# A change to a kernel

A Trainium2 kernel in raw Bass. Each change is traced through the code before it is run; then its result is given, and at the end why.

## The inputs

From the reference program:

~~~python
D_MODEL = 1024
BATCH = 1
SEQ = 512
DEPTH = 2
GRID_W = 64
Q_BLOCK = 128
RET_CHUNK = 128
NORM_EPS = 1e-6
DIFF_HEADS = 4
DIFF_HEAD_DIM = 64
DIFF_V_DIM = 2 * DIFF_HEAD_DIM
DIFF_WIDTH = DIFF_HEADS * DIFF_V_DIM
PARTIAL_ROT_DIM = DIFF_HEAD_DIM // 4
PARTIAL_ROPE_THETA = 500000.0
RET_HEADS = 4
RET_KEY_DIM = 128
RET_VAL_DIM = 128
RET_WIDTH = RET_HEADS * RET_VAL_DIM
RET_ROPE_THETA = 10000.0
GQA_Q_HEADS = 8
GQA_KV_HEADS = 2
GQA_GROUP = GQA_Q_HEADS // GQA_KV_HEADS
GQA_HEAD_DIM = 64
GQA_WIDTH = GQA_Q_HEADS * GQA_HEAD_DIM
AXIAL_DIM = GQA_HEAD_DIM // 2
AXIAL_ROPE_THETA = 10000.0
N_BRANCHES = 3
BRANCH_WIDTH = 512
D_FF = 4 * D_MODEL
IN_COLS = 7424
CTX_LEN = 256
D_MIX = D_MODEL
F_GROUPS = 4
F_GROUP_DIM = 64
F_WIDTH = F_GROUPS * F_GROUP_DIM
MLA_HEADS = 8
QK_NOPE_DIM = 64
QK_ROPE_DIM = 32
V_HEAD_DIM = 64
MLA_WIDTH = MLA_HEADS * V_HEAD_DIM
Q_LORA_RANK = 256
KV_LORA_RANK = 128
CONV_WIDTH = D_MIX - F_WIDTH - MLA_WIDTH
CONV_KERNEL = 31
N_MOD = 6
EPS = 1e-6
def setup_inputs(seed=0):
    out = dict(first_inputs(seed))
    for name, value in second_inputs(seed + 1).items():
        if name != "x":
            out[name + "_2"] = value
    return out
def setup_inputs(seed=0):
    import zlib
    import numpy as np
    out = dict(_drawn_inputs(seed))
    spreads = {}
    factors = {'diff_q_norm': 5.298,
     'diff_k_norm': 5.998,
     'diff_subln': 5.267,
     'ret_group_norm': 7.385,
     'gqa_q_norm': 8.0,
     'gqa_k_norm': 8.0,
     'ctx_2': 8.0,
     'c_ctx_2': 3.646,
     'b_mod_2': 5.203,
     'norm1_g_2': 8.0,
     'q_norm_g_2': 8.0,
     'w_uq_2': 3.764,
     'kv_norm_g_2': 8.0,
     'b_dw_2': 33.455,
     'conv_ln_g_2': 8.0,
     'conv_ln_b_2': 39.998,
     'norm2_g_2': 3.433}
    for name, (base, spread) in spreads.items():
        noise = np.random.default_rng([zlib.crc32(name.encode()), seed]).standard_normal(out[name].shape)
        drawn = base * np.exp(spread * noise) if base else spread * noise
        out[name] = __import__('jax').numpy.asarray(drawn.astype(out[name].dtype))
    for name, factor in factors.items():
        out[name] = (out[name] * factor).astype(out[name].dtype)
    return out
~~~

## The kernel

This version passes the check below. Parts that the changes do not touch are left out, as marked.

~~~python
import math
from contextlib import ExitStack
import numpy as np
import concourse.bass as bass
from concourse import mybir
F32 = mybir.dt.float32
F32R = mybir.dt.float32r
ACT = mybir.ActivationFunctionType
ALU = mybir.AluOpType
AX = mybir.AxisListType
P = 128
SEQ = 512
CTX = 256
ALL = SEQ + CTX
D = 1024
KT = D // P
DEPTH = 2
GRID_W = 64
NORM_EPS = 1e-6
HEAD_EPS = 1e-5
DIFF_HEADS, RET_HEADS, GQA_KV = 4, 4, 2
DIFF_Q, DIFF_K, DIFF_V = 0, 512, 1024
RET_Q, RET_K, RET_V, RET_G = 1536, 2048, 2560, 3072
GQA_Q, GQA_K, GQA_V = 3584, 4096, 4224
GATES = 4352
BRANCHES = 3
QUARTERS = 4
RAW = 4
# ... lines 29 to 31 left out
ROW = {}
# ... lines 33 to 38 left out
    ROW[_name] = _at
# ... lines 40 to 42 left out
class Seq:
    def __init__(self):
        self.n = 0
    def __call__(self, count=1):
# ... lines 47 to 53 stand in the diff
                 layer=None, maps=None, n=None, norm=None, pair=None, part=None, qt=None, root=None, rope=None,
                 scale=None, score=None, slot=None, sq=None, t=None, table=None, tap=None, tile=None, tiles=None,
                 use=None, v=None, what=None):
        self.name, self.width = name, width
        self.aux, self.branch, self.chunk, self.column, self.columns, self.d = aux, branch, chunk, column, columns, d
        self.dst, self.gain, self.gate_reuse, self.h, self.hd, self.head = dst, gain, gate_reuse, h, hd, head
        self.index, self.jt, self.kind, self.last, self.layer, self.maps = index, jt, kind, last, layer, maps
        self.n, self.norm, self.pair, self.part, self.qt, self.root = n, norm, pair, part, qt, root
        self.rope, self.scale, self.score, self.slot, self.sq, self.t = rope, scale, score, slot, sq, t
        self.table, self.tap, self.tile, self.tiles, self.use, self.v = table, tap, tile, tiles, use, v
        self.what = what
# ... lines 65 to 69 left out
def head_schedule(layer, num):
    events, ends = [], []
    def put(at, name, **more):
        s = Step(name, **more)
        events.append((at, len(events), s))
        return s
    def project(use, columns, **more):
        n = len(ends)
        at, apart = (n, 2) if n < 2 else (PARTS * n, 1)
        whole = Step("project", use=use, columns=columns, layer=layer, **more)
        for i in range(PARTS - 1):
            put(at + apart * i, "part", index=i, head=whole)
        events.append((at + apart * (PARTS - 1), len(events), whole))
# ... lines 83 to 89 stand in the diff
            at = end + 1.5
            put(at, "head_norm", rope=r)
# ... lines 92 to 98 stand in the diff
    def finish(at, att, kind, h):
        if kind == "ret":
            mean = put(at + 2, "ret_mean", head=att)
            put(at + 2.3, "ret_centred", head=mean)
            put(at + 2.6, "ret_square", head=att).mean = mean
        final = put(at + 3.6, "final", head=att)
# ... lines 105 to 109 left out
    for use in ("k", 0, "v", 1, 2, 3):
# ... lines 111 to 120 left out
        hd = num["head"]()
        diffs.append(hd)
        for dst, column, name in (("q", DIFF_Q, "diff_q_norm"), ("k", DIFF_K, "diff_k_norm")):
# ... lines 124 to 127 left out
        hd = num["head"]()
        rets.append(hd)
        for dst, column, scale in (("q", RET_Q, 1.0), ("k", RET_K, P ** -0.5)):
# ... lines 131 to 134 left out
    order = [("gqa", j) for j in range(2)] + [("diff", h) for h in range(DIFF_HEADS)] + [("gqa", 2), ("gqa", 3)]
    for n, (kind, part) in enumerate(order):
        hd = diffs[part] if kind == "diff" else None
# ... lines 138 to 153 left out
        at = UNIT_START + UNIT_SPACE * unit + 1.05
        starts.append([at, at + 0.3, at + UNIT_SPACE, at + UNIT_SPACE + 0.3])
    for at in RET_SCORES:
        starts.append([at + 1.4 * t for t in range(4)])
    for h, places in enumerate(starts):
        at = places[0]
# ... lines 160 to 173 left out
    at = ends[-1]
# ... lines 175 to 181 left out
def number_steps(order, num, last):
    for s in order:
        name = s.name
        if name == "part" and s.index == 0:
# ... lines 186 to 192 stand in the diff
                s.earlier_turn, last["value_tile"] = last["value_turn"], s.tile
            if s.use == "swish":
                s.swish, s.earlier_tile = num["swish"](), last["swish_tile"]
                last["swish_tile"] = s.tile
        elif name == "head_norm":
# ... lines 198 to 209 stand in the diff
        elif name == "value_turn":
            s.turn, s.tile = num["turn"](), last["value_tile"]
            last["value_turn"] = s.turn
            s.free_after = -1 if s.hd is None else last.get(("attend", s.hd - 2), -1)
# ... lines 214 to 272 left out
            s.chunk, s.tile = num["chunk"](), num["tile"]()
# ... lines 274 to 284 left out
IN_FOURIER, IN_Q, IN_KV, IN_KR, IN_CONV, IN_GATE = 0, 256, 512, 576, 672, 928
# ... lines 286 to 289 left out
def mixer_schedule(last):
# ... lines 291 to 294 left out
    def chunk(use, column, slot=0):
# ... lines 296 to 306 left out
    order = [chunk("kv", IN_KV), Step("rank_square", norm=kv), chunk("kr", IN_KR), kv, chunk("q", IN_Q), Step("key_rotate"),
# ... lines 308 to 365 left out
def number_mixer(order, num, mark):
# ... lines 367 to 380 left out
        elif s.name in ("fourier_map", "conv_map"):
# ... lines 382 to 409 left out
            mark["row"], mark["row_tile", s.h] = s.ring, s.tile
# ... lines 411 to 420 left out
        elif s.name in ("mla_share", "mla_scale"):
# ... lines 422 to 428 left out
            mark["normed", s.what] = s.normed + s.tiles
# ... lines 430 to 438 left out
    return order
class Plan:
    def __init__(self):
        num = self.num = {k: Seq() for k in (
# ... lines 443 to 449 stand in the diff
            s = Step("layer", layer=layer)
            s.norm1 = self.norm(KT)
            s.heads = number_steps(head_schedule(layer, num), num, last)
            s.heads_split_end = num["split"].n
            s.out = self.linear(KT)
            s.norm2 = self.norm(KT)
            s.mlp = self.linear(2 * KT * QUARTERS)
            s.mlp.tile_m = num["mlp_tile"](KT * QUARTERS)
            self.layers.append(s)
        self.param_aux = num["aux"]()
        self.first_chunks, self.first_tiles = num["chunk"].n, num["tile"].n
# ... lines 461 to 471 left out
            s.mlp.tile_m = num["mlp_tile"](KT * QUARTERS)
            self.second.append(s)
        self.final = self.norm(KT, "mid", SEQ)
        for parts, after in ((self.layers, self.second[0].norm1), (self.second, self.final)):
# ... lines 476 to 479 left out
    def norm(self, tiles, bank="aux", width=SEQ):
        n = self.num
        return Step("norm", tiles=tiles, width=width, sq=n["sq"](tiles), aux=n[bank](), root=n["root"](), v=n["split"](tiles),
                    chunk=n["chunk"].n, tile=n["tile"].n, norm=n["norm"]())
# ... lines 484 to 486 left out
def constants():
    f = np.float32
    pos = np.arange(SEQ, dtype=f)
    def angles(p, dim, theta):
        inv = (f(theta) ** (-np.arange(0, dim, 2, dtype=f) / f(dim))).astype(f)
        return (p[:, None] * inv[None, :]).astype(f).astype(np.float64)
    def table(blocks):
        cos, sin = np.ones((P, SEQ)), np.zeros((P, SEQ))
        for at, ang in blocks:
            n = ang.shape[1]
            for half in range(2):
                cos[at + half * n:at + (half + 1) * n] = np.cos(ang).T
                sin[at + half * n:at + (half + 1) * n] = (2 * half - 1) * np.sin(ang).T
        return cos, sin
    partial = angles(pos, 16, 500000.0)
    ret = angles(pos, P, 10000.0)
# ... lines 503 to 509 stand in the diff
    x = np.arange(TOEPLITZ)[None, :] - (SEQ - P) - np.arange(P)[:, None]
    mask = np.kron(np.eye(2), np.ones((64, 1)))
    inv = (f(10000.0) ** (-np.arange(0, 16, 2, dtype=f) / f(16))).astype(f)
    ang = np.concatenate([np.floor(pos / GRID_W)[:, None] * inv, (pos % GRID_W)[:, None] * inv], axis=-1)
    ang = ang.astype(f).astype(np.float64)
    mcos, msin, mrot = np.ones((P, SEQ)), np.zeros((P, SEQ)), np.zeros((P, P))
    for half in range(2):
        mcos[64 + 16 * half:80 + 16 * half, :SEQ] = np.cos(ang).T
        msin[64 + 16 * half:80 + 16 * half, :SEQ] = (2 * half - 1) * np.sin(ang).T
    for j in range(16):
        mrot[80 + j, 64 + j] = 1.0
        mrot[64 + j, 80 + j] = 1.0
    w = 2 * np.pi * np.outer(np.arange(64), np.arange(64)) / 64
    features = np.concatenate([np.kron(np.eye(2), np.cos(w)), np.kron(np.eye(2), np.sin(w))], axis=1)
    w = 2 * np.pi * (np.outer(np.arange(SEQ), np.arange(SEQ)) % SEQ) / SEQ
    second = {"mla_ropes": np.stack([mcos, msin]).astype(f), "mats2": np.stack([np.ones((P, P)), mrot]).astype(f),
              "dft_features": features.astype(f), "dft_positions": np.stack([np.cos(w), -np.sin(w)]).astype(f)}
    return {**second, "ropes": ropes, "mats": mats, "lag": x.astype(f), "halves_mask": mask.astype(f)}
def build(nc, a, out):
    plan = Plan()
    ctx = ExitStack()
    with ctx:
        def sb(name, shape, dt=F32, scope=ctx):
            return scope.enter_context(nc.sbuf_tensor(name, shape, dt))
        def sem(name):
            return ctx.enter_context(nc.semaphore(name))
# ... lines 536 to 541 left out
        par = sb("par", [P, P])
# ... lines 543 to 566 left out
        root = sb("root", [P, 2, SEQ], scope=one_scope)
        rawb = sb("rawb", [P, 2, SEQ], scope=one_scope)
        vst = rawb
        ropes = sb("ropes", [P, 6, SEQ], scope=one_scope)
# ... lines 571 to 589 left out
        t1, t2 = turned[:, 0], turned[:, 1]
# ... lines 591 to 599 left out
        rotated = sb("rotated", [P, SEQ], scope=head_scope)
# ... lines 601 to 665 left out
        cu = sb("cu", [P, 2, CONV_IN])
        q2 = sb("q2", [P, 3, ALL])
        k2 = sb("k2", [P, 2, ALL])
# ... lines 669 to 674 stand in the diff
        TURNED, OUT = 4, 6
        raw_in = [sem(f"raw_in{r}") for r in range(RAW)]
        w_hi, w_split, chunk_done = sem("w_hi"), sem("w_split"), sem("chunk_done")
        half_in = sem("half_in")
        param_in, const_in, out_done = sem("param_in"), sem("const_in"), sem("out_done")
        x_in = [sem(f"x_in{half}") for half in range(2)]
        mats_in = sem("mats_in")
        pool_const, x_turned, h_in, par_turned, par_ready = (
            sem("pool_const"), sem("x_turned"), sem("h_in"), sem("par_turned"), sem("par_ready"))
        small_sums, small_exp, small_done = sem("small_sums"), sem("small_exp"), sem("small_done")
        bank_evac = [sem(f"bank_evac{b}") for b in range(2)]
        aux_free = [sem(f"aux_free{b}") for b in range(2)]
# ... lines 687 to 693 stand in the diff
        v_ready, hi_ready, lo_ready = sem("v_ready"), sem("hi_ready"), sem("lo_ready")
        pe_passed = sem("pe_passed")
# ... lines 696 to 706 left out
        mod_made, mod_kept, mod_turned = sem("mod_made"), sem("mod_kept"), sem("mod_turned")
# ... lines 708 to 730 left out
        def bank_done(eng, sems, n):
            eng.wait_ge(sems[n % 2], n // 2 + 1)
# ... lines 733 to 755 left out
        def _(sp):
            for half in range(2):
                cols = slice(D // 2 * half, D // 2 * (half + 1))
                sp.dma_start(xrow[:, :, cols], a["x"][0][:, cols].rearrange("(t p) d -> p t d", p=P)).then_inc(x_in[half], 16)
            def rows(name, view, at=0, width=P):
                n = view.shape[0]
                sp.dma_start(prow[ROW[name]:ROW[name] + n, at:at + width], view).then_inc(param_in, 16)
                return 1
            n = 0
            for name in ("attn_norm", "mlp_norm", "ret_group_norm", "norm1_g_2", "norm2_g_2", "q_norm_g_2",
                         "kv_norm_g_2", "b_dw_2", "conv_ln_g_2", "conv_ln_b_2", "diff_subln"):
                n += rows(name, a[name].rearrange("l (k p) -> (l k) p", p=P))
            for name in ("final_norm_g_2", "c_ctx_2"):
                n += rows(name, a[name].rearrange("(k p) -> k p", p=P))
            n += rows("c_2", a["c_2"][0].rearrange("(k p) -> k p", p=P))
            for name in ("diff_q_norm", "diff_k_norm", "gqa_q_norm", "gqa_k_norm"):
# ... lines 772 to 776 left out
            for l in range(DEPTH):
                for i, name in enumerate(("ret_decay_fwd", "ret_decay_bwd")):
                    at = (2 * l + i) * RET_HEADS
                    sp.dma_start(drow[0:1, at:at + RET_HEADS], a[name][l:l + 1]).then_inc(param_in, 16)
                    n += 1
            assert n == PARAM_DMAS
            def slot(chunk):
# ... lines 784 to 804 left out
            def mlp_chunks(first, w_in, w_out, w_mod=None, l=0):
                w1 = w_in.rearrange("(k p) c -> p k c", p=P)
                def quarter(q):
                    for half in range(2):
                        with sp.Fori(0, KT // RAW) as i:
                            for n in range(RAW):
# ... lines 811 to 814 left out
                                if half == 0:
                                    src = w1[:, :, bass.ds(P * KT * q + P * j, P)]
                                else:
                                    src = w_out[bass.ds(D * q, D), bass.ds(P * j, P)].rearrange("(k p) c -> p k c", p=P)
# ... lines 819 to 836 left out
            def tables():
                sp.dma_start(halves_mask[:, :], a["halves_mask"]).then_inc(const_in, 16)
                sp.dma_start(ropes[:, :, :], a["ropes"].rearrange("m p c -> p m c")).then_inc(const_in, 16)
                sp.dma_start(lag[:, :], a["lag"]).then_inc(const_in, 16)
            halves = 0
            for s in plan.layers:
                l = s.layer
                def half_chunk(chunk, dst, first, second):
                    nonlocal halves
                    r = slot(chunk)
                    view = dst(wraw[:, r, :])
                    sp.dma_start(view[0], first).then_inc(half_in, 16)
                    halves += 1
                    sp.wait_ge(half_in, 16 * halves)
# ... lines 851 to 868 stand in the diff
                    if step.name == "part" and step.index == 0:
                        whole = step.head
# ... lines 871 to 903 left out
            for s in plan.second:
# ... lines 905 to 915 left out
                def rotation(step):
                    bank_done(sp, bank_evac, step.source)
                    for to, start in ((64, 80), (80, 64)):
                        sp.dma_start(sq2[to:to + 16, 1, 0:SEQ], sq2[start:start + 16, 0, 0:SEQ]).then_inc(mla_rot_in, 16)
# ... lines 920 to 938 left out
        def _(pool):
            pool.memset(ones_row[:, :], 1.0).then_inc(pool_const, 1)
            pool.memset(ident[:, :], 0.0).then_inc(pool_const, 1)
            pool.wait_ge(pool_const, 2)
# ... lines 943 to 948 stand in the diff
            pool.memset(k2[QK:QK + 1, :, :], 1.0).then_inc(second_const, 1)
        @block.tensor
        def _(pe):
            def chunk_product(bank, slot, width, tile, x_hi, x_lo, ks, part=None, split=None, ready=None):
                whs = whi[:, slot].rearrange("p (k c) -> p k c", c=width)[:, :, tile * P:(tile + 1) * P]
                wls = wlo[:, slot].rearrange("p (k c) -> p k c", c=width)[:, :, tile * P:(tile + 1) * P]
                n = len(ks)
                for i, k in enumerate(ks):
                    if part is not None and i not in part:
                        continue
                    if split is not None:
                        pe.wait_ge(lo_ready, split + k + 1)
# ... lines 961 to 966 left out
            def pair_product(outs, chunks, x_hi, x_lo, width, split):
                parts = [[w[:, chunk % RAW].rearrange("p (k c) -> p k c", c=P) for w in (whi, wlo)] for chunk in chunks]
                for k in range(KT):
                    pe.wait_ge(lo_ready, split + k + 1)
# ... lines 971 to 980 left out
            pe.wait_ge(pool_const, 3)
# ... lines 982 to 998 left out
            pe.wait_ge(param_in, 16 * PARAM_DMAS)
# ... lines 1000 to 1003 left out
            pe.sem_inc(norm_summed, 1)
            def small_products():
                pe.wait_ge(small_sums, 1)
                pe.matmul(ps[:, SCORE + 1, 0:4], mats[:, 1, :], small[:, 16:20], start=True, stop=True)\
                    .then_inc(par_turned, 1)
            def norm(n):
# ... lines 1010 to 1035 left out
            def mod_turn(group):
# ... lines 1037 to 1039 left out
                last.then_inc(mod_turned, 1)
# ... lines 1041 to 1060 left out
            for s in plan.layers:
# ... lines 1062 to 1155 left out
                with pe.Fori(0, KT // RAW) as i:
                    for b in range(RAW):
# ... lines 1158 to 1160 left out
                        chunk_product(ps[:, tile % 2], chunk % RAW, P, 0, ghi, glo, range(KT),
                                      split=s.heads_split_end - KT if b == 0 else None).then_inc(chunk_done, 1)
# ... lines 1163 to 1558 left out
        def _(act):
# ... lines 1560 to 1573 left out
            table = ["exp"]
# ... lines 1575 to 1586 left out
            def root_of(n_root, aux, count, eps, use):
                if n_root >= 2:
                    act.wait_ge(*root_uses[n_root - 2])
                root_uses[n_root] = use
                r = root[:, n_root % 2]
                act.activation(r, ps[:, AUX + aux % 2], ACT.Ln, scale=1.0 / count, bias=eps).then_inc(aux_free[aux % 2], 1)
                bank_done(act, aux_free, aux)
                act.activation(r, r, ACT.Exp, scale=-0.5).then_inc(rstd_ready, 1)
            def squares(n, first, chunk, dst, src, width):
                def tile_square(i, b):
                    tile, slot = first + b, (n.sq + b) % 2
# ... lines 1598 to 1613 left out
            def part_squares(n, turn, dst, src, cut, width):
                def tile_square(j, lo, hi):
                    slot = (n.sq + j) % 2
# ... lines 1617 to 1660 left out
            def wide_norm_in_parts(n, shift):
# ... lines 1662 to 1665 left out
                act.activation(root2[:, 0:SEQ], mid[:, 0:SEQ], ACT.Ln, scale=1.0 / D, bias=NORM_EPS).then_inc(early_log, 1)
# ... lines 1667 to 1669 left out
                for j in range(KT):
# ... lines 1671 to 1675 left out
                    if j == 4:
                        act.wait_ge(norm_summed, n.norm + 1)
# ... lines 1678 to 1703 left out
            def norm(n, between=None):
                act.wait_ge(norm_summed, n.norm + 1)
# ... lines 1706 to 1714 left out
            for s in plan.layers:
# ... lines 1716 to 1719 left out
                if s.layer == 0:
# ... lines 1721 to 1723 left out
                    act.activation(small[:, 20:24], ps[:, SCORE + 1, 0:4], ACT.Exp).then_inc(small_exp, 1)
                for step in s.heads:
                    if step.name == "hi":
                        hi_after(s.norm1.chunk + step.index)
                    elif step.name == "project":
                        act.wait_ge(chunk_done, step.chunk + 1)
                        bank = ps[:, step.tile % 2]
                        if step.use in ("normed", "plain"):
# ... lines 1732 to 1735 left out
                            buffer_wait(act, rope_done, r.n)
# ... lines 1737 to 1739 left out
                        elif step.use == "value":
                            if step.earlier_turn >= 0:
                                act.wait_ge(turn_done, step.earlier_turn + 1)
                            act.activation(vT[:, :], bank, ACT.Copy).then_inc(bank_evac[step.tile % 2], 1)
                        else:
                            if step.earlier_tile >= 0:
                                bank_done(act, bank_evac, step.earlier_tile)
                            sigmoid(gateb[:, step.hd % 2], bank).then_inc(swish_ready, 1)
                    elif step.name == "branch":
                        hi_after(step.chunk)
                    elif step.name == "head_root":
# ... lines 1751 to 1757 stand in the diff
                        if s_.free_after >= 0:
                            act.wait_ge(attended, s_.free_after + 1)
                        act.activation(gv[:, :, :] if s_.hd is None else vb[:, s_.hd % 2],
# ... lines 1761 to 1765 left out
                    elif step.name == "softmax":
                        exp_and_log()
                        sc = step.score
                        if step.earlier_turn >= 0:
                            act.wait_ge(turn_done, step.earlier_turn + 1)
# ... lines 1771 to 1775 left out
                    elif step.name == "turned":
                        act.wait_ge(turn_done, step.head.turn + 1)
                        if step.free_after >= 0:
                            act.wait_ge(attended, step.free_after + 1)
                        dst = gw[step.index] if step.score.kind == "gqa" else wT
                        act.activation(dst[:, :, P * step.score.qt:P * (step.score.qt + 1)],
                                       ps[:, TURN].rearrange("p (t q) -> p t q", t=4), ACT.Copy).then_inc(turn_evac, 1)
                    elif step.name == "attended":
                        att = step.head
                        act.wait_ge(attended, att.att + 1)
                        if att.kind == "gqa":
                            act.activation(bhi[:, BRANCH_TILES["gqa"][att.h]], ps[:, ATT], ACT.Copy).then_inc(gqa_hi, 1)
# ... lines 1788 to 1823 left out
                for j in range(KT):
                    tile = s.out.tile + j
                    act.wait_ge(bank_evac[tile % 2], tile // 2 + 1)
                    gain = ROW["mlp_norm"] + KT * s.layer + j
                    act.activation(uhi[:, j], h[:, j], ACT.Copy, scale=par[:, gain:gain + 1]).then_inc(hi_ready, 1)
# ... lines 1829 to 1831 left out
                act.wait_ge(norm_summed, s.norm2.norm + 1)
# ... lines 1833 to 1836 left out
                def up(q):
                    act.wait_ge(chunk_done, 2 * KT * q + s.mlp.chunk)
                    act.sem_inc(act_passed, 1)
                    with act.Fori(0, KT // RAW) as i:
                        for b in range(RAW):
# ... lines 1842 to 1846 left out
                            act.sem_inc(act_passed, 1)
# ... lines 1848 to 1883 left out
            for s in plan.second:
# ... lines 1885 to 1889 left out
                for step in s.mixer:
                    name, w = step.name, step.width
                    if name == "in":
                        act.wait_ge(chunk_done, step.chunk + 1)
                        src = ring(step.tile)
# ... lines 1895 to 1906 left out
                        else:
                            dst = {"fourier": zf[:, step.slot], "q": cq[:, step.slot], "kv": ckv, "kr": vst2[:, 1]}[step.use]
# ... lines 1909 to 1962 left out
                    elif name == "mla_turned":
# ... lines 1964 to 1967 left out
                        dst = wTx[:, step.index] if step.kind == "main" else wTc[:, :, :].rearrange("p k q -> p (k q)")
                        act.activation(dst, bank, ACT.Exp).then_inc(turned_free[step.turned % 2], 1)
                    elif name == "mla_out":
# ... lines 1971 to 1973 left out
                        src = ps[:, OUT:OUT + 2, :].rearrange("p b c -> p (b c)")
# ... lines 1975 to 2019 left out
                act.wait_ge(norm_summed, s.norm2.norm + 1)
                wide_root(s.norm2.root, mid[:, 0:s.width], (mid_evac, s.norm2.aux + 1), D, NORM_EPS,
                          (m_lo, s.mlp.tile_m + KT * QUARTERS))
                def wide_up(q):
                    act.wait_ge(chunk_done, 2 * KT * q + s.mlp.chunk)
                    act.sem_inc(act_passed, 1)
                    with act.Fori(0, KT // RAW) as i:
                        for b in range(RAW):
# ... lines 2028 to 2034 left out
                            act.wait_ge(m_relu, KT * q + RAW * i + (KT * QUARTERS * l + b + 1))
                            act.activation(m, m, ACT.Square).then_inc(m_square, 1)
                            act.wait_ge(m_square, tile + 1)
                            act.sem_inc(act_passed, 1)
# ... lines 2039 to 2052 left out
            def half_tile(j, half):
                lo, hi = CTX * half, CTX * (half + 1)
                act.wait_ge(final_added, 2 * half + j - KT + 3)
                act.activation(sq2[:, (plan.final.sq + j) % 2, lo:hi], hh[:, j, lo:hi], ACT.Square).then_inc(final_squared, 1)
                gain_of(j, lo, hi)
            def half_root(half):
                r = token_root[:, 2 * half:2 * half + 2]
                act.wait_ge(final_summed, half + 1)
                act.activation(r, half_sums(half)[:, 0:4:2], ACT.Ln, scale=1.0 / D, bias=NORM_EPS).then_inc(final_log, 1)
# ... lines 2062 to 2067 left out
            for j in range(KT - 2):
                chunk, tile = s.mlp.chunk + s.mlp.tiles - KT + j, s.mlp.tile + s.mlp.tiles - KT + j
                act.wait_ge(bank_evac[tile % 2], tile // 2 + 1)
                act.wait_ge(sq_used, plan.final.sq + j - 1)
                act.activation(sq2[:, (plan.final.sq + j) % 2, 0:SEQ], hh[:, j, 0:SEQ], ACT.Square).then_inc(sq_ready, 1)
# ... lines 2073 to 2076 left out
            act.wait_ge(sq_used, plan.final.sq + KT - 2)
# ... lines 2078 to 2086 left out
        def _(dve):
            dve.sem_inc(m_lo, 2)
            links = [0]
            def link(ins):
                links[0] += 1
                ins.then_inc(dve_linked, 1)
                dve.wait_ge(dve_linked, links[0])
            dve.sem_inc(mod_kept, MOD_GROUP)
# ... lines 2095 to 2098 left out
            def small_parameters():
                dve.wait_ge(par_ready, 1)
                dve.wait_ge(const_in, 16 * CONST_DMAS)
                for l in range(DEPTH):
# ... lines 2103 to 2106 left out
                    if l == 0:
                        link(ins)
                ins.then_inc(small_sums, 1)
                dve.wait_ge(small_exp, 1)
                link(dve.tensor_scalar(decays[:, :], small[:, 0:16], -1.0, None, ALU.mult))
                for name, factor in (("diff_q_norm", 64 ** -0.5), ("gqa_q_norm", 64 ** -0.5)):
                    c = par[:, ROW[name]:ROW[name] + DEPTH]
                    link(dve.tensor_scalar(c, c, factor, None, ALU.mult))
                dve.wait_ge(small_exp, 2)
                for l in range(DEPTH):
                    init = 0.8 - 0.6 * math.exp(-0.3 * l)
                    c = par[:, ROW["diff_subln"] + l:ROW["diff_subln"] + l + 1]
# ... lines 2119 to 2124 stand in the diff
                link(dve.memset(silu_parts[:, :, :], 0.0))
                dve.tensor_tensor(silu_parts[:, :, 0:2], silu[:, :, :], c, ALU.mult).then_inc(silu_ready, 1)
            def weight_lo(chunk, turn=0):
# ... lines 2128 to 2135 left out
            def inverse_root(n_root):
                dve.wait_ge(rstd_ready, n_root + 1)
            def rest(n, dst, hi, v=None):
                dve.wait_ge(hi_ready, n + 1)
                dve.tensor_tensor(dst, vst[:, n % 2] if v is None else v, hi.bitcast(F32), ALU.subtract).then_inc(lo_ready, 1)
# ... lines 2141 to 2147 left out
            def sum_square(n, total, squared, i, b, width):
                slot = (n.sq + b) % 2
# ... lines 2150 to 2152 left out
                dve.tensor_tensor(total, total, squared[:, slot, 0:width], ALU.add).then_inc(sq_used, 1)
            def add_tile(n, j, last=False):
                hj = h[:, bass.ds(j, 1), :]
                to = hh[:, bass.ds(j, 1), 0:SEQ] if last else hj
                dve.tensor_tensor(to, hj, ps[:, n % 2:n % 2 + 1], ALU.add).then_inc(bank_evac[n % 2], 1)
# ... lines 2158 to 2167 left out
            def norm_in_halves(n, gain, finish):
                dve.wait_ge(early_root, 1)
                for lo, made, rounded, split, before in ((0, early_v, early_hi, early_lo, 0),
                                                         (CTX, v_ready, hi_ready, lo_ready, n.v)):
                    hi = lo + CTX
                    def rest(j):
                        dve.wait_ge(rounded, before + j + 1)
                        dve.tensor_tensor(ulo[:, j, lo:hi], vst[:, (n.v + j) % 2, lo:hi], uhi[:, j, lo:hi].bitcast(F32),
                                          ALU.subtract).then_inc(split, 1)
                    if lo:
                        inverse_root(n.root)
                    for j in range(KT):
                        if j >= 2:
                            dve.wait_ge(split, before + j - 1)
# ... lines 2182 to 2188 left out
            def norm(n, gain):
# ... lines 2190 to 2197 left out
            def modulation(l):
                bias = par_mod[:, MOD_COLS * l:MOD_COLS * (l + 1)].unsqueeze(2).broadcast_to([P, MOD_COLS, 2])
                link(dve.tensor_tensor(mod[:, l], mod[:, l], bias, ALU.add))
                for i, name in enumerate(("norm1_g_2", "norm2_g_2")):
                    at = KT * (1 + 3 * i)
# ... lines 2203 to 2208 stand in the diff
                    n, before = s.norm1, plan.layers[l - 1]
                    def finish(j):
                        if j == 1:
# ... lines 2212 to 2221 left out
                for step in s.heads:
                    if step.name == "lo":
                        lo_before(s.norm1.chunk + step.index)
                    elif step.name == "project" and step.use == "swish":
                        dve.wait_ge(swish_ready, step.swish + 1)
                        dve.tensor_tensor(gateb[:, step.hd % 2], gateb[:, step.hd % 2], ps[:, step.tile % 2], ALU.mult)\
# ... lines 2228 to 2254 stand in the diff
                        link(dve.tensor_scalar(dlag, lag[:, :], 0.0, small[:, b:b + 1], ALU.min, ALU.mult))
                        if step.units >= 0:
                            for unit in (step.units - 2, step.units - 1):
                                bank_done(dve, score_free, unit)
                        link(dve.tensor_scalar(decay[:, :], lag[:, :], 0.0, decays[:, f:f + 1], ALU.max, ALU.mult))
                        dve.tensor_tensor(decay[:, :], decay[:, :], dlag, ALU.add).then_inc(decay_sum, 1)
                        dve.wait_ge(decay_sum, step.n + 1)
                    elif step.name == "peak":
                        sc = step.score
                        for u in range(sc.unit, sc.unit + 2):
                            dve.wait_ge(score_done, u + 1)
                            dve.tensor_reduce(negmax[:, u % 4:u % 4 + 1], ps[:, SCORE + u % 2], axis=AX.X, op=ALU.max,
                                              negate=True).then_inc(max_ready, 1)
                    elif step.name == "ret_weigh":
# ... lines 2269 to 2273 left out
                        dve.wait_ge(score_done, sc.unit + 1)
# ... lines 2275 to 2294 left out
                    elif step.name == "attended" and step.head.kind == "gqa":
                        tile = BRANCH_TILES["gqa"][step.head.h]
                        dve.wait_ge(gqa_hi, step.head.gqa + 1)
                        dve.tensor_tensor(blo[:, tile], ps[:, ATT], bhi[:, tile].bitcast(F32), ALU.subtract)\
                            .then_inc(att_free, 1)
                    elif step.name == "ret_centred":
                        mean = step.head
                        dve.wait_ge(mean_done, mean.mean + 1)
                        dve.scalar_tensor_tensor(fo[:, :], ps[:, AUX + mean.aux % 2], -1.0 / P, fo[:, :], ALU.mult,
                                                 ALU.add)\
                            .then_inc(aux_free[mean.aux % 2], 1)
# ... lines 2306 to 2324 left out
                    elif step.name == "gate":
# ... lines 2326 to 2328 left out
                        dst = acc[:, step.t] if step.index == 0 else mst[:, step.t]
# ... lines 2330 to 2342 left out
                for j in range(KT):
                    lo_before(s.out.chunk + j)
                    dve.wait_ge(chunk_done, s.out.chunk + j + 1)
                    tile, gain = s.out.tile + j, ROW["mlp_norm"] + KT * l + j
# ... lines 2347 to 2352 left out
                def mods(b, l, group):
# ... lines 2354 to 2358 left out
                    elif b == RAW - 1:
                        dve.wait_ge(mod_turned, made + 1)
                        parts = ps[:, ATT, 0:MOD_GROUP * P].rearrange("p (c s x) -> p c x s", c=MOD_GROUP, x=32)
                        dve.tensor_reduce(mod[:, l, bass.ds(MOD_GROUP * group, MOD_GROUP), :], parts[:, :, 0:2, :],
                                          axis=AX.X, op=ALU.add)
                def quarter(q, n=None):
# ... lines 2365 to 2377 left out
                    if n is plan.second[0].norm1:
                        dve.wait_ge(context_squared, 2)
                        dve.tensor_reduce(root2[:, SEQ:ALL], crow[:, :, :].rearrange("p t (k c) -> p c (t k)", c=CTX),
                                          axis=AX.X, op=ALU.add)
# ... lines 2382 to 2473 left out
            def add_tile(s, n, j, which):
                for v, (lo, hi) in enumerate(pieces(s.width)):
                    hj = hh[:, bass.ds(j, 1), lo:hi]
                    gate = mod[:, s.layer, bass.ds(KT * which + j, 1), v:v + 1]
                    last = dve.scalar_tensor_tensor(hj, ring(n)[:, lo:hi].unsqueeze(1), gate, hj, ALU.mult, ALU.add)
                last.then_inc(bank_evac[n % 2], 1)
            for s in plan.second:
# ... lines 2481 to 2489 left out
                for step in s.mixer:
# ... lines 2491 to 2565 left out
                    elif name == "tap":
# ... lines 2567 to 2575 left out
                        else:
                            dve.wait_ge(dve_linked, last_tap)
                            ins = dve.scalar_tensor_tensor(total, x, g, total, ALU.mult, ALU.add)
# ... lines 2579 to 2623 left out
                dve.sem_inc(v_ready, KT)
# ... lines 2625 to 2688 left out
            half_added(KT - 1, 0)
            half_added(KT - 2, 1)
            rows_out(1, 2)
            half_added(KT - 1, 1)
            rows_out(3, 3)
# ... lines 2694 to 2705 stand in the diff
                                   kind="ExternalInput").ap()
    out = nc.dram_tensor("out", (1, SEQ, D), F32, kind="ExternalOutput").ap()
    build(nc, aps, out)
    return run_bass_kernel_spmd(nc, [arrays], core_ids=[0]).results[0]["out"]
~~~

## The check

Each version is built for the chip and then run in the instruction-level simulator with its race detector on. The run must end, and the outputs must be finite and agree with the reference within bounds. A version can fail by a data race, a semaphore race, a deadlock, NaN or inf, wrong values, a read of memory that it has not written, or a refusal by the build. The simulator fills memory that was never written with NaN and refuses most reads of bytes that still belong to an earlier tile.

## Change 1, to the kernel above

~~~diff
--- before.py
+++ after.py
@@ -47,7 +47,7 @@
         self.n += count
         return self.n - count
 SWAPS = [[(at + n * (1 - half), at + n * half, n) for at in starts for half in range(2)]
-         for starts, n in (((0, 64), 8), ((0,), 64), ((0, 32, 64, 96), 16))]
+         for starts, n in (((0, 64), 8), ((0,), 64), ((0, 64), 32))]
 class Step:
     def __init__(self, name, width=0, aux=None, branch=None, chunk=None, column=None, columns=None, d=None, dst=None,
                  gain=None, gate_reuse=None, h=None, hd=None, head=None, index=None, jt=None, kind=None, last=None,
@@ -83,7 +83,9 @@
         ends.append(at + apart * (PARTS - 1) + 1)
         return ends[-1]
     def rope(dst, slot, table, hd=None, gain=None):
-        return Step("rope", dst=dst, slot=slot, table=table, hd=hd, gain=gain)
+        r = Step("rope", dst=dst, slot=slot, table=table, hd=hd, gain=gain)
+        r.normed = gain is not None
+        return r
     def turn_about(end, r):
         at = end + 0.5
         if r.gain is not None:
@@ -92,7 +94,9 @@
             put(at + 0.4, "head_root", rope=r)
             put(at + 0.9, "head_scale", rope=r)
             at += 2
-        put(at + (1.4 if r.gain is not None else 1.6), "roped", rope=r)
+        if not r.normed:
+            at += 1.6
+        put(at, "roped", rope=r)
     def value(end, kind, hd=None):
         s = put(end + 1.5, "value_turn", kind=kind, hd=hd)
         put(end + 1.9, "value_turned", head=s)
@@ -186,7 +190,7 @@
             s.head.chunk, s.head.tile = num["chunk"](), num["tile"]()
         elif name == "project":
             if s.use in ("normed", "plain"):
-                s.rope.n, s.rope.tile, s.rope.normed = num["rope"](), s.tile, s.use == "normed"
+                s.rope.n, s.rope.tile = num["rope"](), s.tile
             if s.use == "normed":
                 s.rope.sq = num["sq"]()
             if s.use == "value":
@@ -198,12 +202,11 @@
             s.rope.sum_aux = num["aux"]()
         elif name == "head_root":
             s.rope.root = num["root"]()
-        elif name == "head_scale":
-            s.rope.norm = num["normed"]()
         elif name == "roped":
             r = s.rope
             r.rot = num["rot"]()
-            r.rot_in = num["swap"](len(SWAPS[r.table])) + len(SWAPS[r.table])
+            r.swap = num["swap"]()
+            r.rot_in = num["rot_in"](len(SWAPS[r.table])) + len(SWAPS[r.table])
             r.free_after = 0 if r.hd is None else last.get(("scored", r.hd - 2), 0)
             place = (r.dst, r.slot) if r.hd is None else r.hd
             last["ropes", place] = r.rot + 1
@@ -443,7 +446,7 @@
             "max head chunk tile rope sq value swish aux root normed rot turn decay unit pair w attend final_sq "
             "conv_in conv_done conv_normed ring y key_rope mla_rope mla_peak mla_column mla_row query_round key_round mla_turned mla_att mla_out mid "
             "rank_normed "
-            "gqa swap mean split final gate norm norm_tile mlp_tile residual x_turn").split()}
+            "gqa swap rot_in mean split final gate norm norm_tile mlp_tile residual x_turn").split()}
         last = {"value_turn": -1, "swish_tile": -1, "final": -1}
         self.layers = []
         for layer in range(DEPTH):
@@ -503,7 +506,7 @@
     row = angles(np.floor(pos / GRID_W), 32, 10000.0)
     col = angles(pos % GRID_W, 32, 10000.0)
     tables = [table([(0, partial), (64, partial)]), table([(0, ret)]),
-              table([(0, row), (32, col), (64, row), (96, col)])]
+              table([(0, np.concatenate([row, col], axis=1)), (64, np.concatenate([row, col], axis=1))])]
     ropes = np.stack([t[i] for t in tables for i in range(2)]).astype(f)
     halves = np.kron(np.eye(2), np.ones((64, 64)))
     mats = np.stack([halves, np.ones((P, P))]).astype(f)
@@ -669,6 +672,7 @@
         columns = sb("columns", [P, CSUM + 6])
         negmax2 = sb("negmax2", [P, 2, 6])
         shifts = sb("shifts", [P, 2, 2])
+        gain_swapped = sb("gain_swapped", [P, 4 * DEPTH])
         token_root = sb("token_root", [P, 4])
         ps = ctx.enter_context(nc.psum_tensor("ps", [P, 8, 512], F32))
         AUX, SCORE, TURN, ATT = 2, 4, 6, 7
@@ -687,7 +691,8 @@
         score_free = [sem(f"score_free{b}") for b in range(2)]
         turn_evac, att_free = sem("turn_evac"), sem("att_free")
         sq_ready, sq_used, rstd_ready, qn_ready = sem("sq_ready"), sem("sq_used"), sem("rstd_ready"), sem("qn_ready")
-        rot_in, rope_done, turn_done, score_done = sem("rot_in"), sem("rope_done"), sem("turn_done"), sem("score_done")
+        rot_in, rotated_clear, gains_in = sem("rot_in"), sem("rotated_clear"), sem("gains_in")
+        rot_done, rope_done, turn_done, score_done = sem("rot_done"), sem("rope_done"), sem("turn_done"), sem("score_done")
         max_ready, weights_ready, attended = sem("max_ready"), sem("weights_ready"), sem("attended")
         swish_ready, decay_sum, decay_ready = sem("swish_ready"), sem("decay_sum"), sem("decay_ready")
         fsq_ready, fsq_used, mean_done, gqa_hi = sem("fsq_ready"), sem("fsq_used"), sem("mean_done"), sem("gqa_hi")
@@ -851,18 +856,19 @@
                     sp.dma_start(view[1], second).then_inc(raw_in[r], 16)
                 ropes_of = {step.chunk: step.rope for step in s.heads if step.name == "project" and step.rope}
                 def rotations(chunk):
-                    if chunk == s.norm1.chunk + 1:
-                        rotation(chunk - 1)
-                    if chunk > s.norm1.chunk and chunk in ropes_of:
-                        rotation(chunk)
-                def rotation(chunk):
+                    if chunk not in ropes_of:
+                        return
                     r = ropes_of[chunk]
-                    if r.normed:
-                        sp.wait_ge(qn_ready, r.norm + 1)
-                    else:
-                        bank_done(sp, bank_evac, r.tile)
-                    if r.rot:
-                        sp.wait_ge(rope_done, r.rot)
+                    bank_done(sp, bank_evac, r.tile)
+                    sp.wait_ge(rope_done, r.rot)
+                    sp.wait_ge(rotated_clear, l + 1)
+                    if r.swap == 0:
+                        sp.wait_ge(small_done, 1)
+                        sp.wait_ge(pool_const, 4)
+                        for at, name, swaps in ((2 * DEPTH, "gqa_q_norm", SWAPS[2]), (0, "diff_q_norm", SWAPS[0])):
+                            for to, start, n in swaps:
+                                sp.dma_start(gain_swapped[to:to + n, at:at + 2 * DEPTH],
+                                             par[start:start + n, ROW[name]:ROW[name] + 2 * DEPTH]).then_inc(gains_in, 16)
                     for to, start, n in SWAPS[r.table]:
                         sp.dma_start(rotated[to:to + n, :], rawb[start:start + n, r.n % 2, :]).then_inc(rot_in, 16)
                 for step in s.heads:
@@ -943,6 +949,10 @@
             pool.affine_select(out=ident[:, :], in_=ident[:, :], compare_op=ALU.not_equal, fill=1.0, base=0,
                                pattern=[[-1, P]], channel_multiplier=1).then_inc(pool_const, 1)
             pool.wait_ge(pool_const, 3)
+            pool.memset(gain_swapped[:, :], 0.0).then_inc(pool_const, 1)
+            pool.memset(rotated[:, :], 0.0).then_inc(rotated_clear, 1)
+            pool.wait_ge(mod_turned, 2 * KT // RAW * QUARTERS)
+            pool.memset(rotated[:, :], 0.0).then_inc(rotated_clear, 1)
             pool.wait_ge(mod_turned, 2 * KT // RAW * QUARTERS * DEPTH)
             pool.memset(columns[:, :], 0.0).then_inc(second_const, 1)
             pool.wait_ge(second_const, 1)
@@ -1751,7 +1761,7 @@
                         exp_and_log()
                         r = step.rope
                         act.wait_ge(sq_used, r.sq + 1)
-                        root_of(r.root, r.sum_aux, 64, NORM_EPS, (qn_ready, r.norm + 1))
+                        root_of(r.root, r.sum_aux, 64, NORM_EPS, (rope_done, r.rot + 1))
                     elif step.name == "value_turned":
                         s_ = step.head
                         act.wait_ge(turn_done, s_.turn + 1)
@@ -2119,6 +2129,7 @@
                     link(dve.tensor_scalar(c, c, 1.0 - init, None, ALU.mult))
                     link(dve.scalar_tensor_tensor(neg_lam[:, l:l + 1], small[:, 21 + 2 * l:22 + 2 * l], -init,
                                                   small[:, 20 + 2 * l:21 + 2 * l], ALU.add, ALU.subtract))
+                dve.sem_inc(small_done, 1)
             def silu_of_conditions():
                 dve.wait_ge(silu_sig_ready, 1)
                 c = par[:, ROW["c_2"]:ROW["c_2"] + 2 * KT].rearrange("p (v k) -> p k v", v=2)
@@ -2203,6 +2214,7 @@
                     g = par[:, ROW[name] + KT * l:ROW[name] + KT * (l + 1)].unsqueeze(2).broadcast_to([P, KT, 2])
                     link(dve.scalar_tensor_tensor(modgain[:, l, i], mod[:, l, at:at + KT, :], 1.0, g, ALU.add, ALU.mult))
             dve.wait_ge(par_ready, 1)
+            dve_gains = 16 * (len(SWAPS[0]) + len(SWAPS[2]))
             for s in plan.layers:
                 l = s.layer
                 if l:
@@ -2228,27 +2240,35 @@
                             .then_inc(bank_evac[step.tile % 2], 1)
                     elif step.name == "head_scale":
                         r = step.rope
-                        inverse_root(r.root)
                         bank_done(dve, bank_evac, r.tile)
-                        dve.scalar_tensor_tensor(rawb[:, r.n % 2], rawb[:, r.n % 2], par[:, r.gain:r.gain + 1],
-                                                 root[:, r.root % 2], ALU.mult, ALU.mult).then_inc(qn_ready, 1)
+                        dve.wait_ge(rot_in, 16 * r.rot_in)
+                        dve.wait_ge(gains_in, dve_gains)
+                        src, swapped = rawb[:, r.n % 2], r.gain - ROW["diff_q_norm"]
+                        dve.scalar_tensor_tensor(src, src, par[:, r.gain:r.gain + 1], ropes[:, 2 * r.table], ALU.mult,
+                                                 ALU.mult)
+                        link(dve.scalar_tensor_tensor(rotated[:, :], rotated[:, :], gain_swapped[:, swapped:swapped + 1],
+                                                      ropes[:, 2 * r.table + 1], ALU.mult, ALU.mult))
                     elif step.name == "roped":
                         r = step.rope
+                        src = rawb[:, r.n % 2]
                         if r.normed:
-                            dve.wait_ge(qn_ready, r.norm + 1)
+                            link(dve.tensor_tensor(t1, src, rotated[:, :], ALU.add))
+                            inverse_root(r.root)
                         else:
                             bank_done(dve, bank_evac, r.tile)
-                        src = rawb[:, r.n % 2]
-                        link(dve.tensor_tensor(t1, src, ropes[:, 2 * r.table], ALU.mult))
-                        dve.wait_ge(rot_in, 16 * r.rot_in)
-                        link(dve.tensor_tensor(t2, rotated[:, :], ropes[:, 2 * r.table + 1], ALU.mult))
+                            link(dve.tensor_tensor(t1, src, ropes[:, 2 * r.table], ALU.mult))
+                            dve.wait_ge(rot_in, 16 * r.rot_in)
+                            link(dve.tensor_tensor(t2, rotated[:, :], ropes[:, 2 * r.table + 1], ALU.mult))
                         if r.free_after:
                             dve.wait_ge(score_done, r.free_after)
                         if r.hd is None:
                             dst = gq[:, r.slot] if r.dst == "gq" else gk[:, :]
                         else:
                             dst = qb[:, r.hd % 2] if r.dst == "q" else kb[:, r.hd % 2]
-                        dve.tensor_tensor(dst, t1, t2, ALU.add).then_inc(rope_done, 1)
+                        if r.normed:
+                            dve.tensor_tensor(dst, t1, root[:, r.root % 2], ALU.mult).then_inc(rope_done, 1)
+                        else:
+                            dve.tensor_tensor(dst, t1, t2, ALU.add).then_inc(rope_done, 1)
                         dve.wait_ge(rope_done, r.rot + 1)
                     elif step.name == "decay":
                         f, b = (4 * l + 0) * 2 + step.h, (4 * l + 2) * 2 + step.h
@@ -2694,12 +2714,19 @@
 SECOND_DMAS = 5
 PARAM_DMAS = 11 + 2 + 1 + 8 + 4 + 4
 CONST_DMAS = 3
+def axes_apart(x):
+    shape = x.shape[:-1]
+    return np.swapaxes(x.reshape(*shape, -1, 2, 2, 16), -3, -2).reshape(x.shape)
 def kernel(**inputs):
     import concourse.bacc as bacc
     from concourse.bass_utils import run_bass_kernel_spmd
     nc = bacc.Bacc("TRN2", target_bir_lowering=False, num_devices=1, dynamic_dma_scratch_size=1024)
     arrays, aps = {}, {}
     for name, value in {**inputs, **constants()}.items():
+        if name == "w_in":
+            value = np.concatenate([value[:, :, :GQA_Q], axes_apart(value[:, :, GQA_Q:GQA_V]), value[:, :, GQA_V:]], axis=2)
+        elif name in ("gqa_q_norm", "gqa_k_norm"):
+            value = axes_apart(value)
         value = np.ascontiguousarray(value)
         arrays[f"in_{name}"] = value
         aps[name] = nc.dram_tensor(f"in_{name}", value.shape, mybir.dt.from_np(value.dtype),
~~~

### Trace

1. Hunks in order.
 - `SWAPS[2]` goes from four blocks of 16 to two blocks of 32. The count goes from eight DMAs to four.
 - `rope` sets `normed` from `gain`.
 - `turn_about` puts a normed `roped` at `at` instead of `at + 1.4`.
 - `number_steps` drops the `normed` numbering and splits `swap` from `rot_in`.
 - `tables[2]` is rebuilt as row then column.
 - New SBUF `gain_swapped` [128, 8].
 - New semaphores `rotated_clear`, `gains_in`, `rot_done`.
 - SP `rotations` no longer holds back the first chunk and waits on `bank_evac`, `rope_done`, `rotated_clear`.
 - The first rotation adds gain DMAs.
 - Pool adds three memsets.
 - ACT `head_root` frees `root` by `rope_done`.
 - DVE increments `small_done`, and `head_scale` and `roped` are rewritten.
 - The host permutes `w_in` and the GQA gains.

2. Does the column permutation match the tables? `axes_apart` views 64 dims as (2, 2, 16), that is axis, half, element, and swaps axis with half. A head becomes 32 first-half elements (row 16, column 16) and then 32 second-half elements. `angles(.., 32, ..)` gives 16 columns each, so the concatenation has n = 32. `table` writes it at `at` and `at + 32` with sine signs -1 and +1. `SWAPS[2]` gives (32, 0, 32), (0, 32, 32), (96, 64, 32), (64, 96, 32). These agree. Q and K get the same permutation, so their scores keep their value, and V starts at `GQA_V`, untouched.

3. Is the algebra of the new rope right? The old result was x·g·r·cos + swap(x·g·r)·sin. The root is the same over each group of 64 partitions, since the `halves` matrix sums each group, and both swap sets stay inside a group. So it factors out: (x·g·cos + swap(x)·swap(g)·sin)·r. The last `tensor_tensor(dst, t1, root...)` applies it. Rows outside the partial swap have sine 0 and need finite `rotated`.

4. Which column of `gain_swapped` is read? `swapped = r.gain - ROW["diff_q_norm"]`. The DMAs fill columns 0..3 from `diff_q_norm` onward and 4..7 from `gqa_q_norm` onward. With the four names loaded in that order, two rows each, diff q/k are 0..3 and GQA q/k are 4..7. The row table itself is left out. `dve_gains` is 16·(4+4) = 128, and eight gain DMAs give 128. The memset before them is ordered by `pool_const` 4, and scaled gains by `small_done`.

5. Can the in-place write to `rawb` overtake a reader? The SP DMAs read it, and `head_scale` waits the full `rot_in` total before writing. ACT's square of the bank or of `rawb` is in left-out lines, so whether `bank_evac` covers it cannot be read. The first `scalar_tensor_tensor` has no increment of its own. The second is linked and follows it in the strict FIFO of VectorE, and the two touch different data, so the link covers both before `roped` reads them. The operands are all SBUF, full 128 partitions, with a [P, 1] scalar, which is legal.

6. `rotated` is one buffer. Who hands it from one rope to the next? SP runs `sp.wait_ge(rope_done, r.rot)` before its DMAs. For the first rope of layer 0, `r.rot` is 0 and this passes at once. For the second, `r.rot` is 1, so its DMAs start only after the first `roped` has completed. That increment is on DVE: `.then_inc(rope_done, 1)`.

7. DVE now waits for those same DMAs earlier: `dve.wait_ge(rot_in, 16 * r.rot_in)` moved from `roped` into `head_scale`. In the passing code `head_scale` waited only for the bank and the root. Is `head_scale` of rope n+1 ever scheduled before `roped` of rope n? That is a question of schedule times, so these are worked out next.

8. `project` places n = 0 at 0 and n = 1 at 1, both with `apart` 2. The end is `at + apart * (PARTS - 1) + 1`. Call the first end E. The second is E + 1, whatever `PARTS` is. The loop `for use in ("k", 0, "v", ...)` makes these two the GQA key and the first GQA query, both with a gain. Inside `turn_about`, `at = end + 1.5`, `head_scale` goes at `at + 0.9` = end + 2.4, and `roped` goes at end + 3.5 (formerly end + 4.9).
 - key: head_scale E + 2.4, roped E + 3.5
 - query 0: head_scale E + 3.4, roped E + 4.5

9. Sorted by time, DVE meets head_scale(key), head_scale(query 0), roped(key), roped(query 0). Run it with numbers for layer 0. The key's four DMAs give `rot_in` 64, and head_scale(key) passes with `r.rot_in` = 4. head_scale(query 0) has `r.rot_in` = 8 and waits for 128. SP issues the query's four DMAs only after `rope_done` reaches 1. `rope_done` 1 comes from roped(key), which sits behind the waiting head_scale(query 0) on the same DVE stream. Nothing else increments `rope_done` or `rot_in` in printed code. The three waits form a cycle.

10. Could numbering save it? `rot` and `rot_in` are given at the `roped` step, in time order: key 0 and 4, query 1 and 8. Swapping them would not help, since the second rope needs the first's completion. The calls of `turn_about` stand in left-out lines 111 to 120. A later end passed for the query alone would avoid the cycle, but the natural call passes the value that `project` returns.

11. A middle trip: for n ≥ 2 the starts are `PARTS * n` with `apart` 1, so ends lie `PARTS` apart. With `PARTS` 2 or more, head_scale at +2.4 + PARTS is after roped at +3.5. Only the first pair, with ends 1 apart, crosses, and it does so in each layer.

12. Remaining places. `root_of` waits for the rope two roots back through `rope_done`, and that rope now reads the root last, so this is right. Layer 1's clear of `rotated` waits on `mod_turned` at half its final count, and SP waits `rotated_clear` 2; the increments are in left-out code. Growth in space is 32 bytes per partition. `rot_done` is declared and unused, which is harmless.

13. Weighing: the arithmetic and gain path hold. The cycle in step 9 depends on fixed schedule offsets, 3.4 against 3.5, and comes at the first two ropes, before any output. The forecast is a hang, with the left-out call of `turn_about` as the main doubt.

Verdict before the run: it deadlocks (chance of passing: 13 in 100).

### Result

The version deadlocked.

~~~text
DeadlockException: Deadlock detected!
simulate(): machine quiescent with 30 timeline(s) still parked — deadlock:
  core 0 I-122: parked on SemWait { wait: SyncWait { sync_type: semaphore, id: 138, ant_name: Some("rope_done"), wait_mode: sem_ge_imm, wait_value: Some(1), wait_reg: None }, receive_overhead_ns: 0 }
  core 0 I-15506: parked on SemWait { wait: SyncWait { sync_type: semaphore, id: 138, ant_name: Some("rope_done"), wait_mode: sem_ge_imm, wait_value: Some(1), wait_reg: None }, receive_overhead_ns: 8 }
  core 0 I-1867: parked on SemWait { wait: SyncWait { sync_type: semaphore, id: 182, ant_name: Some("mod_turned"), wait_mode: sem_ge_imm, wait_value: Some(16), wait_reg: None }, receive_overhead_ns: 35 }
  core 0 I-19739: parked on SemWait { wait: SyncWait { sync_type: semaphore, id: 134, ant_name: Some("rot_in"), wait_mode: sem_ge_imm, wait_value: Some(128), wait_reg: None }, receive_overhead_ns: 11 }
  core 0 I-2083: parked on SemWait { wait: SyncWait { sync_type: semaphore, id: 138, ant_name: Some("rope_done"), wait_mode: sem_ge_imm, wait_value: Some(2), wait_reg: None }, receive_overhead_ns: 29 }
[cut]
~~~

## Trying a fix

Step 9 found this fault: the first two ropes cross. `rot_in` parked at 128 is the second `head_scale`; `rope_done` parked at 1 includes, likely, SP's wait before the second rope's DMAs. The message is cut. Moving `head_scale` to just before its own `roped` separates the pair.

~~~diff
--- before.py
+++ after.py
@@ -93,5 +93,5 @@
             put(at, "head_norm", rope=r)
             put(at + 0.4, "head_root", rope=r)
-            put(at + 0.9, "head_scale", rope=r)
+            put(at + 1.9, "head_scale", rope=r)
             at += 2
         if not r.normed:
~~~

With the first end E, the key runs at E + 3.4 and E + 3.5, the query at E + 4.4 and E + 4.5, so `rope_done` 1 precedes the wait for 128. Every `roped` keeps its place and count, and no space is added. Left-out lines could still hide a race on `rawb` between ACT's square and the earlier write, or on the bytes of `rotated` at its second clear. These doubts weigh less than the clean ordering. Chance of passing: 77 in 100.

The patched version passed the check.

The run confirms that the fault is gone and that nothing behind it fails the check; the patched version was not run on a chip. The forecast's doubts about `rawb` and `rotated` rested on left-out lines, and the check reported no race there. The patch cures the fault. It moves `head_scale` for every normed rope, not only for the first pair: the gap in the schedule between `head_scale` and `roped` goes from 1.1 to 0.1. Shortening `at += 2` was another place to mend, untried.

## Why change 1 failed

The rule comes from the code: a stream must not wait for an event that cannot come until a later step of that same stream has run. DVE runs its steps in the time order of the schedule, so a step that waits must sort behind every DVE step that its event depends on.

The passing kernel also ran the query's `head_scale` before the key's `roped`, but there it did not wait for the rotation DMAs. A chip would hang too: the Trainium skill's page on debugging hangs names unsatisfiable semaphore waits as a cause.

The trace in hindsight. The forecast was right, by the real cause. Steps 8 and 9 decided it, and their offsets recount correctly. Step 9 miscounts once: "The three waits form a cycle." There are two semaphore waits; the third link is program order on DVE. Step 10 rested on the left-out calls of `turn_about`; the result settles that doubt. Steps 5 and 12 also leaned on left-out lines, for ACT's square and for the calls that raise `mod_turned`. Step 12 is inexact there: the increment `last.then_inc(mod_turned, 1)` is printed in `mod_turn`, and its calls are left out. The first run stopped too early to settle either; the patched version kept the waits at both places and passed, so neither fails the check there. The patch does move step 5's write to `rawb` later in the schedule, so its pass does not show how the write at its earlier place would have fared.

To carry over. When a wait moves to an earlier step of a time-sorted schedule, sort the steps of neighbouring items on that engine by their offsets, and check that the event waited for does not depend on a step sorted behind the wait. A step gap larger than the items' spacing, here 1.1 against 1, makes them cross.
